# A change to a kernel

A Trainium2 kernel in Tile. Each change is traced through the code before it is run; then its result is given, and at the end why.

## The inputs

From the reference program:

~~~python
D_MODEL = 1024
BATCH = 1
SEQ = 1024
DEPTH = 1
MEM_LEN = 256
HEAD_DIM = 64
NSA_HEADS = 16
NSA_KV_GROUPS = 4
NSA_HPG = NSA_HEADS // NSA_KV_GROUPS
CMP_LEN = 32
CMP_STRIDE = 16
CMP_HIDDEN = 256
SEL_BLOCK = 64
SEL_TOPK = 8
WINDOW = 512
Q_BLOCK = 128
ROPE_THETA = 500000.0
ROPE_DIM = HEAD_DIM // 4
RNN_WIDTH = D_MODEL
RNN_BLOCKS = 16
RNN_BLOCK_DIM = RNN_WIDTH // RNN_BLOCKS
CONV_WIDTH = 4
RGLRU_C = 8.0
XATTN_HEADS = 4
XATTN_WIDTH = XATTN_HEADS * HEAD_DIM
D_FF = 4 * D_MODEL
N_BRANCHES = 3
RMS_EPS = 1e-6
NSA_Q = NSA_HEADS * HEAD_DIM
NSA_KV = NSA_KV_GROUPS * HEAD_DIM
NSA_GATES = NSA_HEADS * 3
IN_WIDTHS = (NSA_Q, NSA_KV, NSA_KV, NSA_KV, NSA_KV, NSA_KV, NSA_KV, NSA_GATES,
             RNN_WIDTH, RNN_WIDTH, XATTN_WIDTH, N_BRANCHES * D_MODEL)
D_IN = sum(IN_WIDTHS)
kernel_name = "hybrid_nsa_rglru_gated_block"
~~~

The reference program's inputs, by name, type and shape:

~~~text
x: float32 [1, 1024, 1024]
mem: float32 [1, 256, 1024]
g_mix: float32 [1, 1024]
w_in: float32 [1, 1024, 7984]
cmp_pos_k: float32 [1, 32, 64]
cmp_pos_v: float32 [1, 32, 64]
w_cmp_k1: float32 [1, 2048, 256]
w_cmp_k2: float32 [1, 256, 64]
w_cmp_v1: float32 [1, 2048, 256]
w_cmp_v2: float32 [1, 256, 64]
conv_w: float32 [1, 4, 1024]
conv_b: float32 [1, 1024]
w_rg_a: float32 [1, 16, 64, 64]
b_rg_a: float32 [1, 1024]
w_rg_i: float32 [1, 16, 64, 64]
b_rg_i: float32 [1, 1024]
rg_lambda: float32 [1, 1024]
g_mem: float32 [1, 1024]
w_mem_kv: float32 [1, 1024, 512]
w_xo: float32 [1, 256, 1024]
w_o: float32 [1, 1024, 1024]
g_mlp: float32 [1, 1024]
w_up: float32 [1, 1024, 4096]
w_down: float32 [1, 4096, 1024]
g_final: float32 [1024]
~~~

## The kernel

This version passes the check below. Parts that the changes do not touch are left out, as marked.

~~~python
from contextlib import ExitStack
import numpy as np
import concourse.bass as bass
import concourse.tile as tile
from concourse import mybir
from concourse.masks import make_identity
F32 = mybir.dt.float32
F32R = mybir.dt.float32r
BF16 = mybir.dt.bfloat16
AF = mybir.ActivationFunctionType
OP = mybir.AluOpType
AX = mybir.AxisListType
PSUM = bass.MemoryType.PSUM
DRAM = bass.MemoryType.DRAM
P = 128
S = 1024
D = 1024
KC = D // P
M = 256
G = 4
HPG = 4
HD = 64
NQ = S // P
NCMP = 63
FF = 4096
BIG = 1.0e30
NEG = -3.0e38
EPS = 1e-6
GROUP_CHUNK = 0
KV_CHUNK = 12
QX_CHUNK = 16
RNN_CHUNK = 18
N_CHUNKS = 58
EARLY = 6.0
MIX = 1.5
def seq(gens):
    for g in gens:
        yield from g
class Weave:
    def __init__(self, fill):
        self.fill, self.done, self.wait = fill, set(), None
        self.cost_lead = self.cost_fill = 0.0
        self.open = True
    def lead(self, gen, ratio):
        for item in gen:
            if isinstance(item, str):
                self.done.add(item)
                continue
            self.cost_lead += item * ratio
            while self.open and self.cost_fill < self.cost_lead:
                if not self.step():
                    break
    def step(self):
        if self.wait is not None and self.wait not in self.done:
            return False
        self.wait = None
        item = next(self.fill, None)
        if item is None:
            self.open = False
        elif isinstance(item, str):
            self.wait = item
        else:
            self.cost_fill += item
        return True
    def drain(self):
        while self.open:
            assert self.step(), self.wait
def body(tc, A, out):
    nc = tc.nc
    act, dve, pool, pe = nc.scalar, nc.vector, nc.gpsimd, nc.tensor
    dma = nc.sync.dma_start
    with ExitStack() as top:
        const = top.enter_context(tc.tile_pool(name="const", bufs=1))
        dram = top.enter_context(tc.tile_pool(name="dram", bufs=1, space=DRAM))
        big = top.enter_context(tc.tile_pool(name="big", bufs=1))
        w4 = top.enter_context(tc.tile_pool(name="w4", bufs=1))
        def actT(dt, name):
            return [[big.tile([P, 4, 512], dt, name=name, tag="ut", bufs=8) for _ in range(2)] for _ in range(2)]
        def cols(t, k, c0, w):
            return t[k // 4][c0 // 512][:, k % 4, c0 % 512:c0 % 512 + w]
        def rw(name, dt=F32, shape=(P, S)):
            return w4.tile(list(shape), dt, name=name, tag="rw", bufs=6)
        def half(name, dt=F32):
            return w4.tile([P, 512], dt, name=name, tag="rh", bufs=2)
        def half2(name, dt=F32):
            return w4.tile([P, 512], dt, name=name, tag="rs", bufs=2)
        def st(name, dt=F32, shape=(P, S)):
            return w4.tile(list(shape), dt, name=name, tag="st", bufs=2)
        xts = []
        for t in range(NQ):
            if t < 6:
                xt = rw("xn")
            else:
                xt = w4.tile([P, D], F32, name="xn", tag=("whi", "wlo")[t - 6], bufs=2)
            dma(xt, A["x"][t * P:(t + 1) * P, :])
            xts.append(xt)
        def load_const(name, shape):
            t = const.tile(shape, F32, name="c_" + name)
            dma(t, A[name])
            return t
        ident = const.tile([P, P], F32, name="ident")
# ... lines 102 to 114 left out
        gates = const.tile([P, NQ, 48], F32, name="gates")
        cp = const.tile([P, KC], F32, name="cp")
        cn = const.tile([P, KC], F32, name="cn")
        cn2 = const.tile([P, KC], F32, name="cn2")
        KCA = const.tile([P, G, 64], F32R, name="KCA")
        KCB = const.tile([P, G, 64], F32R, name="KCB")
        VC = const.tile([64, G, P], F32R, name="VC")
        q_hi = dram.tile([G, 6, HD, S], F32, name="q_hi")
        q_lo = dram.tile([G, 6, HD, S], F32, name="q_lo")
        v_d = dram.tile([2, G, P, NQ, P], F32, name="v_d")
        kv_d = dram.tile([2, 256, S], F32, name="kv_d")
        x_hi = dram.tile([4, HD, S + M], F32, name="x_hi")
        x_lo = dram.tile([4, HD, S + M], F32, name="x_lo")
        vm_d = dram.tile([P, 8, P], F32, name="vm_d")
        ox_d = dram.tile([2, P, S], F32, name="ox_d")
        yx_d = dram.tile([KC, P, S], F32, name="yx_d")
        yn_d = dram.tile([KC, P, S], F32, name="yn_d")
        yr_d = dram.tile([KC, P, S], F32, name="yr_d")
        tn_d = dram.tile([KC, P, S], F32, name="tn_d")
        y_d = [dram.tile([KC, P, 512], F32, name=f"y_d{x}") for x in range(2)]
        def soft_plus(pl):
            def t(n):
                return pl.tile([P, KC], F32, name=n, bufs=1)
# ... lines 138 to 155 left out
        def rms_scale(src, junk):
            ss = const.tile([P, 1], F32, name="rms_ss", bufs=4)
            act.activation(junk, src, AF.Square, accum_out=ss)
            r = const.tile([P, 1], F32, name="rms_r", bufs=4)
            dve.tensor_scalar(r, ss, 1.0 / D, EPS, OP.mult, OP.add)
            act.activation(r, r, AF.Sqrt)
            dve.reciprocal(r, r)
            return r
        def split(hi, lo, src, hi_eng=None, lo_eng=None):
            if hi_eng is dve:
                dve.tensor_copy(hi, src)
            else:
                act.activation(hi, src, AF.Copy)
            (lo_eng or dve).tensor_tensor(lo, src, hi, OP.subtract)
        def mm3(ps, sh, sl, mh, ml, first, last):
            pe.matmul(ps, sh, mh, start=first, stop=False)
            pe.matmul(ps, sh, ml, start=False, stop=False)
            pe.matmul(ps, sl, mh, start=False, stop=last)
        def load_split(src, shape):
            raw = w4.tile(shape, F32, name="wraw", tag="wraw", bufs=2)
            dma(raw, src)
            hi = w4.tile(shape, F32R, name="whi", tag="whi", bufs=2)
            lo = w4.tile(shape, F32R, name="wlo", tag="wlo", bufs=2)
            split(hi, lo, raw, lo_eng=pool)
            return hi, lo
        psum = top.enter_context(tc.tile_pool(name="psum", bufs=1, space=PSUM))
        with ExitStack() as mid:
            def ps_g():
                return psum.tile([P, 512], F32, name="psg", tag="psg", bufs=2)
            def ps_t():
                return psum.tile([P, 512], F32, name="pst", tag="pst", bufs=2)
            def ps_o():
                return psum.tile([P, 512], F32, name="pso", tag="pso", bufs=1)
            def ps_s():
                return psum.tile([P, 512], F32, name="pss", tag="pss", bufs=3)
# ... lines 191 to 204 left out
            def tok_dst(th, tl, j):
                def f(kh):
                    js = slice((j % 4) * P, (j % 4) * P + P)
                    return th[kh][j // 4][:, :, js], tl[kh][j // 4][:, :, js]
                return f
            uh = actT(F32R, "uh")
            ul = actT(F32R, "ul")
            def z_chunk(ci, halves=(0, 1)):
                wh, wl = load_split(A["wz"][ci], [P, KC, P])
                for hf in halves:
                    ps = ps_g()
                    for k in range(KC):
                        mm3(ps, wh[:, k, :], wl[:, k, :], cols(uh, k, hf * 512, 512), cols(ul, k, hf * 512, 512), k == 0, k == KC - 1)
                    yield hf, ps
            with tc.tile_pool(name="e0", bufs=1) as e0:
                gmix = e0.tile([P, D], F32, name="gmix")
                dma(gmix, A["g_mix"].unsqueeze(0).broadcast_to([P, D]))
                for j in range(NQ):
                    xn = e0.tile([P, D], F32, name="xnj", bufs=3)
                    norm_transposed(xts[j], xn, (gmix[:, :512], gmix[:, 512:]), tok_dst(uh, ul, j))
                soft_plus(e0)
                mh = e0.tile([P, KC, M], F32R, name="mh")
                ml = e0.tile([P, KC, M], F32R, name="ml")
                gmem = e0.tile([P, D], F32, name="gmem")
                dma(gmem, A["g_mem"].unsqueeze(0).broadcast_to([P, D]))
                mts = []
                for t in range(2):
                    xt = e0.tile([P, D], F32, name="mn", bufs=2)
                    dma(xt, A["mem"][t * P:(t + 1) * P, :])
                    mts.append(xt)
                def kv_raw(kv):
                    for ch in range(2):
                        zt = rw("zkv")
                        for hf, ps in z_chunk(KV_CHUNK + kv * 2 + ch):
                            act.activation(zt[:, hf * 512:hf * 512 + 512], ps, AF.Copy)
                        dma(kv_d[kv, ch * P:(ch + 1) * P, :], zt)
                kv_raw(0)
                kv_raw(1)
                for t in range(2):
                    xn = e0.tile([P, D], F32, name="xnj", bufs=3)
                    norm_transposed(mts[t], xn, (gmem[:, :512], gmem[:, 512:]), lambda kh: (mh[:, 4 * kh:4 * kh + 4, t * P:(t + 1) * P],
                                                                  ml[:, 4 * kh:4 * kh + 4, t * P:(t + 1) * P]))
                for ch in range(2):
# ... lines 248 to 251 left out
                    kh = e0.tile([P, M], F32R, name="kh", bufs=2)
                    kl = e0.tile([P, M], F32R, name="kl", bufs=2)
# ... lines 254 to 256 left out
                VM = e0.tile([P, 8, P], F32R, name="VM")
# ... lines 258 to 271 left out
            def gelu2(dst, t, z):
                act.activation(t, z, AF.Square)
                dve.tensor_scalar(t, t, 0.044715, 1.0, OP.mult, OP.add)
                dve.tensor_tensor(t, t, z, OP.mult)
                act.activation(t, t, AF.Tanh, scale=float(np.sqrt(2.0 / np.pi)))
                dve.scalar_tensor_tensor(dst, t, 1.0, z, OP.add, OP.mult)
            with tc.tile_pool(name="e1", bufs=1) as e1:
                rope_c = e1.tile([48, S], F32, name="rope_c")
                dma(rope_c, A["rope_c"])
                rope_s = e1.tile([48, S], F32, name="rope_s")
                dma(rope_s, A["rope_s"])
                def group_proj(g):
                    z0, z1 = rw("z0"), rw("z1")
                    for i, z in ((0, z0), (1, z1)):
                        for hf, ps in z_chunk(GROUP_CHUNK + 3 * g + i):
                            act.activation(z[:, hf * 512:hf * 512 + 512], ps, AF.Copy)
                            yield 5.2
                    for hf in range(2):
                        cs = slice(hf * 512, hf * 512 + 512)
                        t = [e1.tile([48, 512], F32, name=f"rt{i}", bufs=2) for i in range(3)]
                        pool.tensor_tensor(t[0], z0[0:48, cs], rope_c[:, cs], OP.mult)
                        dve.tensor_tensor(t[1], z1[0:48, cs], rope_s[:, cs], OP.mult)
                        pool.tensor_tensor(t[2], z0[0:48, cs], rope_s[:, cs], OP.mult)
                        dve.tensor_tensor(z0[0:48, cs], t[0], t[1], OP.subtract)
                        dve.tensor_tensor(t[0], z1[0:48, cs], rope_c[:, cs], OP.mult)
                        dve.tensor_tensor(z1[0:48, cs], t[0], t[2], OP.add)
                    def store(i, zh, zl):
                        for dst, s in ((q_hi, zh.bitcast(F32)), (q_lo, zl.bitcast(F32))):
                            if i < 2:
                                dma(dst[g, :, 8 * i:8 * i + 8, :], s[0:48])
                                dma(dst[g, 0:5, 16 + 16 * i:32 + 16 * i, :], s[48:128])
                            else:
                                dma(dst[g, 0:5, 48:64, :], s[0:80])
                                dma(dst[g, 5, 16:64, :], s[80:128])
                    for i, z in ((0, z0), (1, z1)):
                        zh, zl = rw("zh", F32R), rw("zl", F32R)
                        split(zh, zl, z)
                        store(i, zh, zl)
                    zh, zl = rw("zh", F32R), rw("zl", F32R)
                    for hf, ps in z_chunk(GROUP_CHUNK + 3 * g + 2):
                        sl = slice(hf * 512, hf * 512 + 512)
                        split(zh[:, sl], zl[:, sl], ps)
                        yield 5.2
                    store(2, zh, zl)
                def q_cross(ch):
                    qh, ql = rw("qxh", F32R), rw("qxl", F32R)
                    for hf, ps in z_chunk(QX_CHUNK + ch):
                        sl = slice(hf * 512, hf * 512 + 512)
                        split(qh[:, sl], ql[:, sl], ps)
                        yield 5.2
                    dma(x_hi[2 * ch:2 * ch + 2, :, :S], qh.bitcast(F32))
                    dma(x_lo[2 * ch:2 * ch + 2, :, :S], ql.bitcast(F32))
                def v_tokens(a):
                    w = [load_split(A["wtok"][a][:, 4 * x:4 * x + 4, :], [P, 4, 280]) for x in range(2)]
                    for j in range(NQ):
                        ps = ps_g()
                        for k in range(KC):
                            wh, wl = w[k // 4]
                            mm3(ps[:, :280], cols(uh, k, j * P, P), cols(ul, k, j * P, P), wh[:, k % 4, :], wl[:, k % 4, :],
                                k == 0, k == KC - 1)
                        vs = e1.tile([P, 4, P], F32R, name="vs", bufs=2)
                        v = ps[:, :256].rearrange("p (b d) -> p b d", d=HD)
                        act.activation(vs[:, :, :HD], v, AF.Copy)
                        dve.tensor_tensor(vs[:, :, HD:], v, vs[:, :, :HD], OP.subtract)
                        gt = gates[:, j, a * 24:(a + 1) * 24]
                        act.activation(gt, ps[:, 256:280], AF.Tanh, scale=0.5)
                        dve.tensor_scalar(gt, gt, 0.5, 0.5, OP.mult, OP.add)
                        for b in range(2):
                            dma(v_d[b, 2 * a:2 * a + 2, :, j, :].rearrange("g p d -> p g d"),
                                vs[:, 2 * b:2 * b + 2].bitcast(F32))
                        yield 2.8
                def compress(kv, w1, w2, posn):
                    pl = e1
                    X = pl.tile([P, G, S], F32, name="X", bufs=1)
# ... lines 346 to 348 left out
                    pos = pl.tile([P, 16], F32, name="pos", bufs=2)
                    dma(pos, A[posn])
                    w2r = pl.tile([P, 2, HD], F32, name="w2r", bufs=2)
                    dma(w2r, A[w2])
                    w2h = pl.tile([P, 2, HD], F32R, name="w2h", bufs=2)
                    w2l = pl.tile([P, 2, HD], F32R, name="w2l", bufs=2)
                    split(w2h, w2l, w2r)
                    NW = G * NCMP
                    hp = [ps_s(), ps_s()]
                    for j in range(16):
# ... lines 359 to 361 left out
                        xh = pl.tile([P, G, NCMP], F32R, name="xh", bufs=3)
                        xl = pl.tile([P, G, NCMP], F32R, name="xl", bufs=3)
# ... lines 364 to 370 left out
                        if j % 4 == 3:
                            yield 1.8
                    hh = pl.tile([P, 2, G, NCMP + 1], F32R, name="hh", bufs=1)
                    hl = pl.tile([P, 2, G, NCMP + 1], F32R, name="hl", bufs=1)
                    for c in range(2):
                        z = pl.tile([P, NW], F32, name="gz", bufs=2)
                        t = pl.tile([P, NW], F32, name="gt", bufs=2)
# ... lines 378 to 382 left out
                    yield 1.8
# ... lines 384 to 388 left out
                    r = pl.tile([64, G, HD], F32, name="cr", bufs=1)
# ... lines 390 to 392 left out
                    yield 1.8
                    if kv == 0:
                        rc = pl.tile([64, 8], F32, name="rcc")
                        dma(rc, A["rope_cc"])
                        rs = pl.tile([64, 8], F32, name="rcs")
# ... lines 398 to 400 left out
                        t = [pl.tile([64, G, 8], F32, name=f"ct{i}") for i in range(4)]
# ... lines 402 to 408 left out
                        yield 1.8
# ... lines 410 to 420 left out
                    yield 1.8
                early = Weave(seq([group_proj(0), group_proj(1), group_proj(2), group_proj(3), q_cross(0), q_cross(1),
# ... lines 423 to 427 left out
            ap = ap_stack.enter_context(tc.tile_pool(name="ap", bufs=1))
            def load_kv(srcs_a, srcs_b, vsrc, shape):
                ka = ap.tile(shape, F32R, name="KA", bufs=2)
                kb = ap.tile(shape, F32R, name="KB", bufs=2)
                for o in (0, 64):
                    dma(ka[o:o + 64].bitcast(F32), srcs_a)
                    dma(kb[o:o + 64].bitcast(F32), srcs_b)
                v = st("V", F32R, (P, NQ, P))
                dma(v[:, :vsrc.shape[1], :].bitcast(F32), vsrc)
                return ka, kb, v
            def load_q(a, b):
                q = ap.tile([P, 4, P], F32R, name="Q", bufs=2)
                dma(q[0:64].bitcast(F32), a)
                dma(q[64:128].bitcast(F32), b)
                return q
            def split_p(pt, rows, w):
                ph = ap.tile([P, 512], F32R, name="ph", bufs=2)
                pw = ap.tile([P, 512], F32R, name="pw", bufs=2)
                act.activation(ph[:rows, :w], pt[:rows, :w], AF.Copy)
                dve.tensor_tensor(pw[:rows, :w], pt[:rows, :w], ph[:rows, :w], OP.subtract)
                return ph, pw
            def fold_out(po):
                tmp = ap.tile([64, 512], F32, name="otmp", bufs=1)
                yo = ap.tile([64, 512], F32, name="yo", bufs=1)
                act.activation(tmp, po[64:128], AF.Copy)
                dve.tensor_tensor(yo, po[0:64], tmp, OP.add)
                return yo
            def cross():
                ka, kb, vm = load_kv(x_hi[:, :, S:].rearrange("h d m -> d h m"),
                                     x_lo[:, :, S:].rearrange("h d m -> d h m"), vm_d, [P, 4, M])
                for h in range(4):
                    for hf in range(2):
                        cs = slice(hf * 512, hf * 512 + 512)
                        q = load_q(x_hi[h, :, cs].rearrange("d (t q) -> d t q", q=P),
                                   x_lo[h, :, cs].rearrange("d (t q) -> d t q", q=P))
                        E = ap.tile([P, 4, M], F32, name="xE", tag="E", bufs=6)
                        st = ap.tile([P, 8], F32, name="xst", bufs=2)
                        for tt in range(2):
                            ps = ps_s()
                            for t in range(2):
                                o = ps[:, t * M:(t + 1) * M]
                                pe.matmul(o, q[:, 2 * tt + t, :], ka[:, h, :], start=True, stop=False)
                                pe.matmul(o, q[:, 2 * tt + t, :], kb[:, h, :], start=False, stop=True)
                            pv = ps.rearrange("p (t m) -> p t m", m=M)
                            m2 = st[:, 2 * tt:2 * tt + 2]
                            dve.tensor_reduce(m2, pv, AX.X, OP.max)
                            dve.tensor_scalar(m2, m2, -0.125, None, OP.mult)
                            for t in range(2):
                                c = 2 * tt + t
                                act.activation(E[:, c, :], pv[:, t, :], AF.Exp, bias=st[:, c:c + 1], scale=0.125,
                                               accum_out=st[:, 4 + c:5 + c])
                        dve.reciprocal(st[:, 4:8], st[:, 4:8])
                        for t in range(4):
                            dve.tensor_scalar(E[:, t, :], E[:, t, :], st[:, 4 + t:5 + t], None, OP.mult)
                        yield 0.9
                        po = ps_o()
                        for m in range(2):
                            pt = ps_t()
                            for t in range(4):
                                pe.transpose(pt[:, t * P:(t + 1) * P], E[:, t, m * P:(m + 1) * P], ident)
                            for i, x in enumerate(split_p(pt, P, 512)):
                                pe.matmul(po, vm[:, 4 * m + h, :], x, start=m + i == 0, stop=m + i == 2)
                        r0 = (h % 2) * 64
                        dma(ox_d[h // 2, r0:r0 + 64, cs], fold_out(po))
                        yield 1.8
                oh, ol = [], []
                for k in range(2):
                    raw = w4.tile([P, S], F32, name="oraw", tag="wraw", bufs=2)
                    dma(raw, ox_d[k])
                    a = ap.tile([P, S], F32R, name="oxh", tag="E", bufs=6)
                    b = ap.tile([P, S], F32R, name="oxl", tag="E", bufs=6)
                    split(a, b, raw)
                    oh.append(a)
                    ol.append(b)
                for c in range(KC):
                    wh, wl = load_split(A["w_xo"][c], [P, 2, P])
                    for hf in range(2):
                        cs = slice(hf * 512, hf * 512 + 512)
                        ps = ps_g()
                        for k in range(2):
                            mm3(ps, wh[:, k, :], wl[:, k, :], oh[k][:, cs], ol[k][:, cs], k == 0, k == 1)
                        yx = half2("yx")
                        act.activation(yx, ps, AF.Copy)
                        dma(yx_d[c, :, cs], yx)
                    yield 2.6
                yield "cross"
            def attn_group(g, units):
                nk = (units[-1] + 1) * P
                KV = [load_kv(q_hi[g, 4 + b, :, :nk], q_lo[g, 4 + b, :, :nk], v_d[b, g][:, :nk // P, :], [P, nk])
                      for b in range(2)]
                pending, held = [], []
                def flush():
                    while pending:
                        yield from pending.pop(0)
                for i in units:
# ... lines 523 to 533 left out
                    cS = ap.tile([P, 4, 64], F32, name="cS", bufs=2)
                    cE = ap.tile([P, 4, 64], F32, name="cE", bufs=1)
                    st = ap.tile([P, 8], F32, name="cst", bufs=2)
# ... lines 537 to 548 left out
                    if i >= 4:
                        ns = 2 * nb
                        hs = ap.tile([P, 2, 64], F32, name="hs", bufs=1)
# ... lines 552 to 554 left out
                        im = ap.tile([P, 16], F32, name="im", bufs=1)
                        rp = ap.tile([P, 16], F32, name="rp", bufs=1)
                        m8 = ap.tile([P, 8], F32, name="m8", bufs=1)
# ... lines 558 to 565 left out
                        smask = ap.tile([P, S], BF16, name="smask", bufs=1)
# ... lines 567 to 572 left out
                    yield 0.9
                    def cmp_out(unit=unit, cS=cS, wc=wc):
                        pt = ps_t()
                        for h in range(HPG):
                            pe.transpose(pt[:wc, h * P:(h + 1) * P], cS[:, h, :wc], ident)
                        ps = split_p(pt, wc, 512)
                        def pv():
                            unit["po"] = ps_o()
                            for n, m in enumerate(ps):
                                pe.matmul(unit["po"], VC[:wc, g, :], m[:wc], start=n == 0, stop=False)
                        held.append(pv)
                        if len(held) > 1:
                            held.pop(0)()
                        yield 0.9
                    def sub_out(Es, V, k0, n, p, last, unit=unit):
                        for b in range(0, n, 2):
                            bs = min(2, n - b)
                            pt = ps_t()
                            for x in range(bs):
                                for hh in range(2):
                                    c = (2 * x + hh) * P
                                    pe.transpose(pt[:, c:c + P], Es[hh][:, (b + x) * P:(b + x + 1) * P], ident)
                            ph, pw = split_p(pt, P, bs * 256)
                            def pv(b=b, bs=bs, ph=ph, pw=pw):
                                po = unit["po"][:, p * 256:(p + 1) * 256]
                                for m in (ph, pw):
                                    for x in range(bs):
                                        fin = last and b + x == n - 1 and m is pw
                                        pe.matmul(po, V[:, k0 + b + x, :], m[:, x * 256:x * 256 + 256],
                                                  start=False, stop=fin)
                            held.append(pv)
                            if len(held) > 1:
                                held.pop(0)()
                            yield 0.434 * bs
                    def finish(unit=unit, ts=ts):
                        while held:
                            held.pop(0)()
                        yo = fold_out(unit["po"])
                        dma(yn_d[2 * g:2 * g + 2].rearrange("c (e d) t -> d (c e) t", d=HD)[:, :, ts],
                            yo.rearrange("d (h q) -> d h q", q=P))
                        yield 0.0
                    subs = [(1, 0), (1, 1), (0, 0), (0, 1)]
                    for si, (br, p) in enumerate(subs):
# ... lines 616 to 620 left out
                        sx = ap.tile([P, 8], F32, name="sx", bufs=4)
                        Es = []
                        for hh in range(2):
                            E = ap.tile([P, S], F32, name="E", tag="E", bufs=6)
# ... lines 625 to 646 left out
                        yield 0.217 * n
# ... lines 648 to 657 left out
            def rnn_main(c):
                xr, xc, xh, xl, r, gi = W0, W1, W2, W3, W4, W5
                pool.memset(xr[:, 0:3], 0.0)
                for hf, ps in z_chunk(RNN_CHUNK + c):
                    act.activation(xr[:, 3 + hf * 512:3 + hf * 512 + 512], ps, AF.Copy)
                    yield 5.2
                wr = ap.tile([P, 2, P], F32, name="gwr", bufs=1)
# ... lines 665 to 668 left out
                wh = ap.tile([P, 2, P], F32R, name="gwh", bufs=1)
                wl = ap.tile([P, 2, P], F32R, name="gwl", bufs=1)
                split(wh, wl, wr)
                dve.tensor_scalar(xc, xr[:, 0:S], convw[:, c, 0:1], convb[:, c:c + 1], OP.mult, OP.add)
                for k in range(1, 4):
                    dve.scalar_tensor_tensor(xc, xr[:, k:k + S], convw[:, c, k:k + 1], xc, OP.mult, OP.add)
                split(xh, xl, xc, hi_eng=dve, lo_eng=pool)
                yield 0.0
                gr = W0[:, 0:S]
                for hf, ps in z_chunk(RNN_CHUNK + 8 + c):
                    act.activation(gr[:, hf * 512:hf * 512 + 512], ps, AF.Copy)
                    yield 5.2
# ... lines 681 to 698 left out
                yield 2.6
# ... lines 700 to 707 left out
                for hf, ps in z_chunk(RNN_CHUNK + 24 + c):
                    cs = slice(hf * 512, hf * 512 + 512)
# ... lines 710 to 712 left out
                    yield 5.2
                yield "cross"
                for hf, ps in z_chunk(RNN_CHUNK + 32 + c):
                    cs = slice(hf * 512, hf * 512 + 512)
# ... lines 717 to 723 left out
                    yield 5.2
            def gate_n(c):
                for hf, ps in z_chunk(RNN_CHUNK + 16 + c):
                    t = half("gm")
                    act.activation(t, ps, AF.Tanh, scale=0.5)
                    dma(tn_d[c, :, hf * 512:hf * 512 + 512], t)
                    yield 5.2
            def merge_gates(c, halves=(0, 1)):
                yield f"attn{c // 2}0"
                for hf in halves:
                    cs = slice(hf * 512, hf * 512 + 512)
                    y = half2("y")
                    dma(y, yr_d[c, :, cs])
                    n = half2("yn")
                    dma(n, yn_d[c, :, cs])
                    t = half("tn")
                    dma(t, tn_d[c, :, cs])
                    dve.scalar_tensor_tensor(n, t, 1.0, n, OP.add, OP.mult)
                    pool.tensor_tensor(y, y, n, OP.add)
                    dma(y_d[hf][c], y)
                    yield 0.0
            order = [gate_n(c) for c in range(KC)]
            for c in range(KC):
                order.append(rnn_main(c))
                if c in (3, 5):
                    order += [merge_gates(c - 3), merge_gates(c - 2)]
                if c == 7:
                    order[-1:-1] = [merge_gates(4), merge_gates(5)]
            mix = Weave(seq(order))
# ... lines 753 to 755 left out
            ap_stack.close()
            wo_stack = mid.enter_context(ExitStack())
            op = wo_stack.enter_context(tc.tile_pool(name="wo", bufs=1))
            woh = op.tile([P, KC, D], F32R, name="woh")
            wol = op.tile([P, KC, D], F32R, name="wol")
            def load_wo():
                for k in range(KC):
                    raw = rw("woraw")
                    dma(raw, A["w_o"][k * P:(k + 1) * P, :])
                    split(woh[:, k, :], wol[:, k, :], raw, lo_eng=pool)
                    yield
# ... lines 767 to 774 left out
            def out_proj():
                for j in range(NQ):
                    ts = slice(j * P, (j + 1) * P)
                    yh = w4.tile([P, KC, P], F32R, name="yh", tag="whi", bufs=2)
                    yl = w4.tile([P, KC, P], F32R, name="yl", tag="wlo", bufs=2)
# ... lines 780 to 785 left out
                    h.append(rw("h") if j < 6 else w4.tile([P, D], F32, name="h", tag="wraw", bufs=2))
# ... lines 787 to 810 left out
        with ExitStack() as late:
            mp = late.enter_context(tc.tile_pool(name="ml", bufs=1))
            NB = 2
            NBLK = FF // P // NB
            for fb in range(NBLK):
                wu, ah, al, dh, dl = [], [], [], [], []
                for f in range(NB):
# ... lines 818 to 820 left out
                    wh = w4.tile([P, KC, P], F32R, name="uh2", tag="whi", bufs=2)
                    wl = w4.tile([P, KC, P], F32R, name="ul2", tag="wlo", bufs=2)
                    split(wh, wl, raw, lo_eng=pool)
                    wu.append((wh, wl))
                    ah.append(mp.tile([P, S], F32R, name="ah", tag="ah", bufs=4))
                    al.append(mp.tile([P, S], F32R, name="al", tag="al", bufs=4))
# ... lines 827 to 829 left out
                for f, hf in order:
# ... lines 831 to 834 left out
                    r = mp.tile([P, 512], F32, name="relu", bufs=2)
# ... lines 836 to 839 left out
                for f in range(NB):
# ... lines 841 to 843 left out
                    d_h = mp.tile([P, D], F32R, name="dh", tag="dh", bufs=3)
                    d_l = mp.tile([P, D], F32R, name="dl", tag="dl", bufs=3)
# ... lines 846 to 848 left out
                if fb == NBLK - 1:
                    gf = mp.tile([P, D], F32, name="gf", tag="gf", bufs=1)
# ... lines 851 to 868 left out
    cols = []
# ... lines 870 to 887 left out
def _rope(pos, n):
    inv = (1.0 / (np.float32(500000.0) ** (np.arange(0, 16, 2, dtype=np.float32) / np.float32(16)))).astype(np.float32)
    ang = pos.astype(np.float32)[:, None] * inv[None, :]
    return np.cos(ang).astype(np.float32), np.sin(ang).astype(np.float32)
def _constants():
# ... lines 893 to 913 left out
    return {
        "npad": npad, "floor": floor,
        "rope_c": np.ascontiguousarray(np.tile(c.T, (6, 1))), "rope_s": np.ascontiguousarray(np.tile(s.T, (6, 1))),
# ... lines 917 to 921 left out
    cols, tok = _chunk_columns()
    def chunked(w):
        k, n = w.shape
        return w.reshape(k // P, P, n // P, P).transpose(2, 1, 0, 3)
    def vec(v):
        return v.reshape(KC, P).T
# ... lines 928 to 951 left out
def kernel(**inputs):
    import concourse.bacc as bacc
    from concourse.bass_utils import run_bass_kernel_spmd
    arrays = _layout(inputs)
    nc = bacc.Bacc("TRN2", target_bir_lowering=False, num_devices=1)
    A = {n: nc.dram_tensor("in_" + n, a.shape, mybir.dt.from_np(a.dtype), kind="ExternalInput").ap()
         for n, a in arrays.items()}
    out = nc.dram_tensor("out", (S, D), F32, kind="ExternalOutput").ap()
    with tile.TileContext(nc) as tc:
        body(tc, A, out)
    r = run_bass_kernel_spmd(nc, [{"in_" + n: a for n, a in arrays.items()}], core_ids=[0])
    return r.results[0]["out"].reshape(1, S, D)
~~~

## The check

Each version is built for the chip and then run in the instruction-level simulator with its race detector on. The run must end, and the outputs must be finite and agree with the reference within bounds. A version can fail by a data race, a semaphore race, a deadlock, NaN or inf, wrong values, a read of memory that it has not written, or a refusal by the build. The simulator fills memory that was never written with NaN and refuses most reads of bytes that still belong to an earlier tile. Tile gives a tile its slot at its first write; tiles of one tag take their slots in the order in which the code first writes them, while other ready work may be reordered; a deadlock over slots is found when the kernel is built.

## Change 1, to the kernel above

~~~diff
--- before.py
+++ after.py
@@ -32,42 +32,59 @@
 RNN_CHUNK = 18
 N_CHUNKS = 58
 EARLY = 6.0
-MIX = 1.5
+MIX = 1.2
+PIN = True
 def seq(gens):
     for g in gens:
         yield from g
+class TensorQueue:
+    def __init__(self, tc):
+        self.tc, self.cost, self.pinned = tc, 0.0, False
+    def _add(self, ins, cols):
+        self.cost += cols / 2400.0 + 0.0025
+        if self.pinned:
+            self.tc.keep_in_program_order(ins)
+    def matmul(self, out, w, x, start, stop):
+        n = 1
+        for d in out.shape[1:]:
+            n *= d
+        self._add(self.tc.nc.tensor.matmul(out, w, x, start=start, stop=stop), n)
+    def transpose(self, out, x, ident):
+        self._add(self.tc.nc.tensor.transpose(out, x, ident), 256)
 class Weave:
-    def __init__(self, fill):
-        self.fill, self.done, self.wait = fill, set(), None
-        self.cost_lead = self.cost_fill = 0.0
+    def __init__(self, pe, fill):
+        self.pe, self.fill, self.done, self.wait = pe, fill, set(), None
+        self.ahead = 0.0
         self.open = True
     def lead(self, gen, ratio):
-        for item in gen:
+        while True:
+            c = self.pe.cost
+            item = next(gen, self)
+            if item is self:
+                return
             if isinstance(item, str):
                 self.done.add(item)
-                continue
-            self.cost_lead += item * ratio
-            while self.open and self.cost_fill < self.cost_lead:
-                if not self.step():
-                    break
+            self.ahead += (self.pe.cost - c) * ratio
+            while self.open and self.ahead > 0 and self.step():
+                pass
     def step(self):
         if self.wait is not None and self.wait not in self.done:
             return False
+        c = self.pe.cost
         self.wait = None
-        item = next(self.fill, None)
-        if item is None:
+        item = next(self.fill, self)
+        if item is self:
             self.open = False
         elif isinstance(item, str):
             self.wait = item
-        else:
-            self.cost_fill += item
+        self.ahead -= self.pe.cost - c
         return True
     def drain(self):
         while self.open:
             assert self.step(), self.wait
 def body(tc, A, out):
     nc = tc.nc
-    act, dve, pool, pe = nc.scalar, nc.vector, nc.gpsimd, nc.tensor
+    act, dve, pool, pe = nc.scalar, nc.vector, nc.gpsimd, TensorQueue(tc)
     dma = nc.sync.dma_start
     with ExitStack() as top:
         const = top.enter_context(tc.tile_pool(name="const", bufs=1))
@@ -209,12 +226,27 @@
                 return f
             uh = actT(F32R, "uh")
             ul = actT(F32R, "ul")
-            def z_chunk(ci, halves=(0, 1)):
-                wh, wl = load_split(A["wz"][ci], [P, KC, P])
-                for hf in halves:
+            plan = []
+            ready = {}
+            def load_ahead():
+                if plan and plan[0] not in ready:
+                    ready[plan[0]] = load_split(A["wz"][plan[0]], [P, KC, P])
+            def z_chunk(ci, fine=True):
+                if plan:
+                    assert plan[0] == ci
+                    load_ahead()
+                    plan.pop(0)
+                    wh, wl = ready.pop(ci)
+                    load_ahead()
+                else:
+                    wh, wl = load_split(A["wz"][ci], [P, KC, P])
+                for hf in (0, 1):
                     ps = ps_g()
                     for k in range(KC):
-                        mm3(ps, wh[:, k, :], wl[:, k, :], cols(uh, k, hf * 512, 512), cols(ul, k, hf * 512, 512), k == 0, k == KC - 1)
+                        mm3(ps, wh[:, k, :], wl[:, k, :], cols(uh, k, hf * 512, 512), cols(ul, k, hf * 512, 512),
+                            k == 0, k == KC - 1)
+                        if fine and k % 2 and k < KC - 1:
+                            yield None, None
                     yield hf, ps
             with tc.tile_pool(name="e0", bufs=1) as e0:
                 gmix = e0.tile([P, D], F32, name="gmix")
@@ -235,7 +267,7 @@
                 def kv_raw(kv):
                     for ch in range(2):
                         zt = rw("zkv")
-                        for hf, ps in z_chunk(KV_CHUNK + kv * 2 + ch):
+                        for hf, ps in z_chunk(KV_CHUNK + kv * 2 + ch, False):
                             act.activation(zt[:, hf * 512:hf * 512 + 512], ps, AF.Copy)
                         dma(kv_d[kv, ch * P:(ch + 1) * P, :], zt)
                 kv_raw(0)
@@ -284,8 +316,11 @@
                     z0, z1 = rw("z0"), rw("z1")
                     for i, z in ((0, z0), (1, z1)):
                         for hf, ps in z_chunk(GROUP_CHUNK + 3 * g + i):
+                            if ps is None:
+                                yield
+                                continue
                             act.activation(z[:, hf * 512:hf * 512 + 512], ps, AF.Copy)
-                            yield 5.2
+                            yield
                     for hf in range(2):
                         cs = slice(hf * 512, hf * 512 + 512)
                         t = [e1.tile([48, 512], F32, name=f"rt{i}", bufs=2) for i in range(3)]
@@ -309,16 +344,22 @@
                         store(i, zh, zl)
                     zh, zl = rw("zh", F32R), rw("zl", F32R)
                     for hf, ps in z_chunk(GROUP_CHUNK + 3 * g + 2):
+                        if ps is None:
+                            yield
+                            continue
                         sl = slice(hf * 512, hf * 512 + 512)
                         split(zh[:, sl], zl[:, sl], ps)
-                        yield 5.2
+                        yield
                     store(2, zh, zl)
                 def q_cross(ch):
                     qh, ql = rw("qxh", F32R), rw("qxl", F32R)
                     for hf, ps in z_chunk(QX_CHUNK + ch):
+                        if ps is None:
+                            yield
+                            continue
                         sl = slice(hf * 512, hf * 512 + 512)
                         split(qh[:, sl], ql[:, sl], ps)
-                        yield 5.2
+                        yield
                     dma(x_hi[2 * ch:2 * ch + 2, :, :S], qh.bitcast(F32))
                     dma(x_lo[2 * ch:2 * ch + 2, :, :S], ql.bitcast(F32))
                 def v_tokens(a):
@@ -339,7 +380,7 @@
                         for b in range(2):
                             dma(v_d[b, 2 * a:2 * a + 2, :, j, :].rearrange("g p d -> p g d"),
                                 vs[:, 2 * b:2 * b + 2].bitcast(F32))
-                        yield 2.8
+                        yield
                 def compress(kv, w1, w2, posn):
                     pl = e1
                     X = pl.tile([P, G, S], F32, name="X", bufs=1)
@@ -369,7 +410,7 @@
                                 xh.rearrange("p g n -> p (g n)"), xl.rearrange("p g n -> p (g n)"),
                                 j == 0, j == 15)
                         if j % 4 == 3:
-                            yield 1.8
+                            yield
                     hh = pl.tile([P, 2, G, NCMP + 1], F32R, name="hh", bufs=1)
                     hl = pl.tile([P, 2, G, NCMP + 1], F32R, name="hl", bufs=1)
                     for c in range(2):
@@ -380,7 +421,7 @@
                         v = z.rearrange("p (g n) -> p g n", n=NCMP)
                         act.activation(hh[:, c, :, :NCMP], v, AF.Copy)
                         dve.tensor_tensor(hl[:, c, :, :NCMP], v, hh[:, c, :, :NCMP], OP.subtract)
-                    yield 1.8
+                    yield
                     po = ps_t()
                     for g in range(G):
                         for c in range(2):
@@ -390,7 +431,7 @@
                     pool.memset(r, 0.0)
                     act.activation(r[:NCMP], po[:NCMP, :G * HD].rearrange("p (g d) -> p g d", d=HD), AF.Copy,
                                    scale=0.5)
-                    yield 1.8
+                    yield
                     if kv == 0:
                         rc = pl.tile([64, 8], F32, name="rcc")
                         dma(rc, A["rope_cc"])
@@ -406,7 +447,7 @@
                         dve.tensor_tensor(t[3], x1, rs, OP.mult)
                         dve.tensor_tensor(x1, t[0], t[1], OP.subtract)
                         dve.tensor_tensor(x2, t[2], t[3], OP.add)
-                        yield 1.8
+                        yield
                         pk = ps_t()
                         for g in range(G):
                             pe.transpose(pk[:64, g * 64:(g + 1) * 64], r[:, g, :], ident[:64, :64])
@@ -418,8 +459,8 @@
                     else:
                         act.activation(VC[:, :, :HD], r, AF.Copy)
                         dve.tensor_tensor(VC[:, :, HD:], r, VC[:, :, :HD], OP.subtract)
-                    yield 1.8
-                early = Weave(seq([group_proj(0), group_proj(1), group_proj(2), group_proj(3), q_cross(0), q_cross(1),
+                    yield
+                early = Weave(pe, seq([group_proj(0), group_proj(1), group_proj(2), group_proj(3), q_cross(0), q_cross(1),
                                    v_tokens(0), v_tokens(1)]))
                 early.lead(seq([compress(0, "w_cmp_k1", "w_cmp_k2", "pos_k"),
                                 compress(1, "w_cmp_v1", "w_cmp_v2", "pos_v")]), EARLY)
@@ -479,7 +520,7 @@
                         dve.reciprocal(st[:, 4:8], st[:, 4:8])
                         for t in range(4):
                             dve.tensor_scalar(E[:, t, :], E[:, t, :], st[:, 4 + t:5 + t], None, OP.mult)
-                        yield 0.9
+                        yield
                         po = ps_o()
                         for m in range(2):
                             pt = ps_t()
@@ -489,7 +530,7 @@
                                 pe.matmul(po, vm[:, 4 * m + h, :], x, start=m + i == 0, stop=m + i == 2)
                         r0 = (h % 2) * 64
                         dma(ox_d[h // 2, r0:r0 + 64, cs], fold_out(po))
-                        yield 1.8
+                        yield
                 oh, ol = [], []
                 for k in range(2):
                     raw = w4.tile([P, S], F32, name="oraw", tag="wraw", bufs=2)
@@ -509,7 +550,7 @@
                         yx = half2("yx")
                         act.activation(yx, ps, AF.Copy)
                         dma(yx_d[c, :, cs], yx)
-                    yield 2.6
+                    yield
                 yield "cross"
             def attn_group(g, units):
                 nk = (units[-1] + 1) * P
@@ -570,7 +611,7 @@
                         sel_mask = smask[:, :nb * P]
                     else:
                         sel_mask = wmask[:, 640 - nb * P:]
-                    yield 0.9
+                    yield
                     def cmp_out(unit=unit, cS=cS, wc=wc):
                         pt = ps_t()
                         for h in range(HPG):
@@ -583,7 +624,7 @@
                         held.append(pv)
                         if len(held) > 1:
                             held.pop(0)()
-                        yield 0.9
+                        yield
                     def sub_out(Es, V, k0, n, p, last, unit=unit):
                         for b in range(0, n, 2):
                             bs = min(2, n - b)
@@ -603,14 +644,14 @@
                             held.append(pv)
                             if len(held) > 1:
                                 held.pop(0)()
-                            yield 0.434 * bs
+                            yield
                     def finish(unit=unit, ts=ts):
                         while held:
                             held.pop(0)()
                         yo = fold_out(unit["po"])
                         dma(yn_d[2 * g:2 * g + 2].rearrange("c (e d) t -> d (c e) t", d=HD)[:, :, ts],
                             yo.rearrange("d (h q) -> d h q", q=P))
-                        yield 0.0
+                        yield
                     subs = [(1, 0), (1, 1), (0, 0), (0, 1)]
                     for si, (br, p) in enumerate(subs):
                         k0, n, mask = ((0, nb, sel_mask), (i + 1 - wb, wb, wmask[:, 640 - wb * P:]))[br]
@@ -644,7 +685,7 @@
                         dve.tensor_tensor(sx[:, 4:6], sx[:, 4:6], gts[:, 2 * p:2 * p + 2, 1 + br], OP.mult)
                         dve.tensor_scalar(Es[0][:, :nw], Es[0][:, :nw], sx[:, 4:5], None, OP.mult)
                         act.activation(Es[1][:, :nw], Es[1][:, :nw], AF.Copy, scale=sx[:, 5:6])
-                        yield 0.217 * n
+                        yield
                         yield from flush()
                         if si == 0:
                             pending.append(cmp_out())
@@ -659,8 +700,11 @@
                 xr, xc, xh, xl, r, gi = W0, W1, W2, W3, W4, W5
                 pool.memset(xr[:, 0:3], 0.0)
                 for hf, ps in z_chunk(RNN_CHUNK + c):
+                    if ps is None:
+                        yield
+                        continue
                     act.activation(xr[:, 3 + hf * 512:3 + hf * 512 + 512], ps, AF.Copy)
-                    yield 5.2
+                    yield
                 wr = ap.tile([P, 2, P], F32, name="gwr", bufs=1)
                 pool.memset(wr, 0.0)
                 for i, n in enumerate(("w_rg_a", "w_rg_i")):
@@ -673,11 +717,14 @@
                 for k in range(1, 4):
                     dve.scalar_tensor_tensor(xc, xr[:, k:k + S], convw[:, c, k:k + 1], xc, OP.mult, OP.add)
                 split(xh, xl, xc, hi_eng=dve, lo_eng=pool)
-                yield 0.0
+                yield
                 gr = W0[:, 0:S]
                 for hf, ps in z_chunk(RNN_CHUNK + 8 + c):
+                    if ps is None:
+                        yield
+                        continue
                     act.activation(gr[:, hf * 512:hf * 512 + 512], ps, AF.Copy)
-                    yield 5.2
+                    yield
                 for i, (dst, b) in enumerate(((r, ba), (gi, bi))):
                     for hf in range(2):
                         cs = slice(hf * 512, hf * 512 + 512)
@@ -696,7 +743,7 @@
                     pool.tensor_tensor(gi[:, cs], gi[:, cs], tau, OP.mult)
                 hs = gi
                 dve.tensor_tensor_scan(hs, r, gi, 0.0, OP.mult, OP.add)
-                yield 2.6
+                yield
                 t = W1
                 act.activation(t, gr, AF.Square)
                 dve.tensor_scalar(t, t, 0.044715, 1.0, OP.mult, OP.add)
@@ -706,13 +753,19 @@
                 y = W5
                 pool.tensor_tensor(y, gr, hs, OP.mult)
                 for hf, ps in z_chunk(RNN_CHUNK + 24 + c):
+                    if ps is None:
+                        yield
+                        continue
                     cs = slice(hf * 512, hf * 512 + 512)
                     t = half("gm")
                     act.activation(t, ps, AF.Tanh, scale=0.5)
                     dve.scalar_tensor_tensor(y[:, cs], t, 1.0, y[:, cs], OP.add, OP.mult)
-                    yield 5.2
+                    yield
                 yield "cross"
                 for hf, ps in z_chunk(RNN_CHUNK + 32 + c):
+                    if ps is None:
+                        yield
+                        continue
                     cs = slice(hf * 512, hf * 512 + 512)
                     s = half2("ysrc")
                     dma(s, yx_d[c, :, cs])
@@ -721,13 +774,16 @@
                     dve.scalar_tensor_tensor(t, t, 1.0, s, OP.add, OP.mult)
                     pool.tensor_tensor(y[:, cs], y[:, cs], t, OP.add)
                     dma(yr_d[c, :, cs], y[:, cs])
-                    yield 5.2
+                    yield
             def gate_n(c):
                 for hf, ps in z_chunk(RNN_CHUNK + 16 + c):
+                    if ps is None:
+                        yield
+                        continue
                     t = half("gm")
                     act.activation(t, ps, AF.Tanh, scale=0.5)
                     dma(tn_d[c, :, hf * 512:hf * 512 + 512], t)
-                    yield 5.2
+                    yield
             def merge_gates(c, halves=(0, 1)):
                 yield f"attn{c // 2}0"
                 for hf in halves:
@@ -741,18 +797,22 @@
                     dve.scalar_tensor_tensor(n, t, 1.0, n, OP.add, OP.mult)
                     pool.tensor_tensor(y, y, n, OP.add)
                     dma(y_d[hf][c], y)
-                    yield 0.0
-            order = [gate_n(c) for c in range(KC)]
+                    yield
+            order = []
             for c in range(KC):
-                order.append(rnn_main(c))
+                order += [gate_n(c), rnn_main(c)]
+                plan += [RNN_CHUNK + 8 * x + c for x in (2, 0, 1, 3, 4)]
                 if c in (3, 5):
                     order += [merge_gates(c - 3), merge_gates(c - 2)]
                 if c == 7:
-                    order[-1:-1] = [merge_gates(4), merge_gates(5)]
-            mix = Weave(seq(order))
+                    order[-2:-2] = [merge_gates(4), merge_gates(5)]
+            pe.pinned = PIN
+            load_ahead()
+            mix = Weave(pe, seq(order))
             mix.lead(cross(), MIX)
             for g in range(G):
                 mix.lead(attn_group(g, range(NQ)), MIX)
+            pe.pinned = False
             ap_stack.close()
             wo_stack = mid.enter_context(ExitStack())
             op = wo_stack.enter_context(tc.tile_pool(name="wo", bufs=1))
~~~

### Trace

Step 1. The diff, in its order.
- Constants: `MIX` 1.5 to 1.2, `PIN = True`.
- `TensorQueue`: wraps matmul and transpose, adds a cost, and when pinned calls `keep_in_program_order(ins)`.
- `Weave`: steps by measured cost in `ahead` instead of yielded numbers.
- `pe` becomes a `TensorQueue`.
- `z_chunk`: takes weights from `ready`, loads the next planned chunk early (tags `wraw`, `whi`, `wlo`, bufs=2 each), and yields `None, None` at k=1,3,5 (tag `psg`).
- `kv_raw`: passes `False`.
- `group_proj`, `q_cross`, `rnn_main`, `gate_n`: skip items whose ps is None; bare yields everywhere.
- `order` interleaves `gate_n(c)` with `rnn_main(c)`; `plan` lists the chunks; the merge insertion moves to -2; pinning is on around `mix`.

Step 2. Does the new generator protocol lose work? `next(gen, self)` returns the Weave itself only at exhaustion, and a bare yield gives None, which is not a string. Costs are taken from `pe.cost` before and after, so a None item still counts. The `while ... self.step(): pass` loop leaves on a blocked wait. In `z_chunk`, k=1,3,5 yield None and k=7 falls to `yield hf, ps`. Each consumer tests `if ps is None`, so none reads a half-accumulated bank, and `kv_raw` passes `fine=False`. Closed.

Step 3. Does `plan` match the calls? For c=0 the plan is 18+16=34, 18, 26, 42, 50. `gate_n(0)` asks `RNN_CHUNK + 16 + c` = 34; `rnn_main(0)` asks 18, 26, 42, 50. For c=7 it is 41, 25, 33, 49, 57, the last below N_CHUNKS = 58. The assert holds on each trip. `plan` is empty during e0 and e1, so those callers take the else branch.

Step 4. Is a gate merged before its DRAM rows exist? At c=3, `merge_gates(0)` and `merge_gates(1)` follow `rnn_main(3)`, so `tn_d[0]` and `tn_d[1]` are already written. At c=7, `order[-2:-2]` puts merges 4 and 5 ahead of `gate_n(7)`, `rnn_main(7)`; their rows come from c=4 and 5. Some of the lines following `mix.lead` are left out. The reordering itself shows no missing producer.

Step 5. PSUM under fine interleaving: chunk hf holds one `psg` slot while cross uses the other. Cross's next `ps_g()` can take the slot that its own `act.activation(yx, ps, AF.Copy)` frees. An open group and a cross group sit in different bank-sized tiles, so `start=True` in one does not clear the other's bits: the Trainium skill's PSUM page limits the clearing on trn2 to the bank written. Closed.

Step 6. How many `whi` slots are held in the middle of a chunk? On entering chunk ci, `wh, wl = ready.pop(ci)` keeps one pair, and the following `load_ahead()` writes the next pair. Tag `whi` has bufs=2, as has `wlo`. So from a chunk's entry to its final matmul both slots of each tag are occupied. Popping the Python dictionary releases no slot; later matmuls still read the tile.

Step 7. Who else takes those tags during the weave? `cross()` has `wh, wl = load_split(A["w_xo"][c], [P, 2, P])`, so `whi` and `wlo` again. In the earlier version a partly emitted chunk held one slot, and the w_xo pairs cycled through the other. Is the fill in the middle of a chunk when w_xo trip 0 is emitted?

Step 8. Cost by hand. A 512-column matmul costs 512/2400 + 0.0025 = 0.2158, a 256-column one 0.1092.
- One cross attention trip: 8 score matmuls, 0.873; 8 transposes, 0.873; 4 PV matmuls, 0.863. Total 2.610.
- Eight trips (h 0..3, hf 0..1): 20.88, times 1.2 = 25.06.
- One fill step: two k, six matmuls, 1.295. A chunk is 8 such steps, 10.36.
- 25.06 / 1.295 = 19.35, so 20 costed steps have run: 8 for chunk 34, 8 for chunk 18, 4 for chunk 26. The bare yield after `split(xh, xl, xc, ...)` costs nothing.

The fill is therefore inside chunk 26 with hf=0 emitted and the 24 matmuls of hf=1 still to come. It has not reached `yield "cross"`, which lies after chunk 42.

Step 9. State at w_xo c=0: `whi` slots hold chunk 26 (24 readers not yet emitted) and chunk 42 (all 48 readers not yet emitted), `wlo` the same. The first write of the w_xo pair comes after that of 42 in code order, so it cannot take 42's slot earlier. It needs a release, and the nearest is that of chunk 26, which depends on its hf=1 matmuls.

Step 10. Could the scheduler run those 24 matmuls first? Their weights and `uh`/`ul` are present. But `pe.pinned = PIN` is set before the weave, so each matmul goes through `self.tc.keep_in_program_order(ins)`. Under the meaning of that name, the 12 w_xo matmuls of c=0 precede the hf=1 matmuls of chunk 26 on the tensor queue. The ring is then:
- w_xo matmul waits for the split that writes its `whi`;
- that write waits for the release of chunk 26's `whi`;
- that release waits for the hf=1 matmuls;
- those are pinned behind the w_xo matmul.

No timing breaks it, since the emission order is fixed by Python and the slots by bufs=2.

Step 11. Does `wraw` offer another way? Its readers are the splits, not the matmuls. The raw tile of w_xo can land, but its split still has no destination. Later trips add nothing: a step size of 1.295 against 12 × 0.2158 × 1.2 = 3.11 per w_xo trip would leave the fill in mid chunk again.

Step 12. Weighing. Protocol, plan order and PSUM groups close. The slot ring at w_xo c=0 is independent of the schedule, given that the pinning call keeps tensor instructions in emission order; the Trainium skill does not say how that call behaves. No read of stale weights is expected, since the slot wait guards the tile. The forecast is that the build finds a deadlock over `whi`/`wlo` slots.

Verdict before the run: it deadlocks (chance of passing: 6 in 100).

### Result

The version deadlocked.

~~~text
DeadlockException: Deadlock detected!
Tile gwr_5960 (needed by I-5961, InstMemset from kernel.py::709) is waiting for a slot of tag 'gwr' (without tag= or offset=, a tile's tag is its name) of pool 'ap' (bufs=1); all of that tag's slots are held by gwr_4676.
Tile gwh_4682 (needed by I-4684, InstActivation from kernel.py::185) is waiting for a slot of tag 'gwh' (without tag= or offset=, a tile's tag is its name) of pool 'ap' (bufs=1); all of that tag's slots are held by gwh_3409.
Tile Q_4284 (needed by I-4285, InstDMACopy from kernel.py::481) is waiting for a slot of tag 'Q' (without tag= or offset=, a tile's tag is its name) of pool 'ap' (bufs=2); all of that tag's slots are held by Q_3920, Q_4081.
Tile KA_6695 (needed by I-6697, InstDMACopy from kernel.py::474) is waiting for a slot of tag 'KA' (without tag= or offset=, a tile's tag is its name) of pool 'ap' (bufs=2); all of that tag's slots are held by KA_3904, KA_3912.
Tile KB_6696 (needed by I-6698, InstDMACopy from kernel.py::475) is waiting for a slot of tag 'KB' (without tag= or offset=, a tile's tag is its name) of pool 'ap' (bufs=2); all of that tag's slots are held by KB_3905, KB_3913.
Tile V_6701 (needed by I-6702, InstDMACopy from kernel.py::477) is waiting for a slot of tag 'st' of pool 'w4' (bufs=2); all of that tag's slots are held by V_3910, V_3918.
Tile whi_3521 (needed by I-3523, InstActivation from kernel.py::185) is waiting for a slot of tag 'whi' (without tag= or offset=, a tile's tag is its name) of pool 'w4' (bufs=2); all of that tag's slots are held by whi_3151, whi_3421.
Tile wraw_3635 (needed by I-3636, InstDMACopy from kernel.py::193) is waiting for a slot of tag 'wraw' (without tag= or offset=, a tile's tag is its name) of pool 'w4' (bufs=2); all of that tag's slots are held by wraw_3519, wraw_3558.
If the tiles on a line above must be live at the same time, raise bufs= for their tag or give some of them another tag.
  line 1020, in kernel: with tile.TileContext(nc) as tc:
~~~

## Trying a fix

Steps 6 to 10 found it: likely `whi_3151` is chunk 26, `whi_3421` chunk 42 and waiting `whi_3521` the first w_xo pair. A repair can take w_xo off the look-ahead's tags; `E` has two spare slots beside the four held by `oh` and `ol`.

~~~diff
--- before.py
+++ after.py
@@ -542,5 +542,9 @@
                     ol.append(b)
                 for c in range(KC):
-                    wh, wl = load_split(A["w_xo"][c], [P, 2, P])
+                    raw = w4.tile([P, 2, P], F32, name="wxraw", tag="wraw", bufs=2)
+                    dma(raw, A["w_xo"][c])
+                    wh = ap.tile([P, 2, P], F32R, name="wxh", tag="E", bufs=6)
+                    wl = ap.tile([P, 2, P], F32R, name="wxl", tag="E", bufs=6)
+                    split(wh, wl, raw, lo_eng=pool)
                     for hf in range(2):
                         cs = slice(hf * 512, hf * 512 + 512)
~~~

Only chunks then take `whi` and `wlo` during the weave, and each new pair waits for a chunk whose matmuls are all emitted earlier. In `E`, four operand tiles plus one w_xo pair make exactly six; the next pair waits for 12 earlier matmuls. The tile size, 1 KiB, fits the 4 KiB slot, so no space is added. `wraw` stays shared, but its splits can now finish. The remaining risk is a ring through left-out lines. Chance of passing: 82 in 100.

The patched version passed the check.

The run confirms that taking w_xo off `whi` and `wlo` ends the deadlock: the version now builds and passes in the simulator. It was not run on a chip. The patch cures the fault: prefetch and pinning stay, and no matmul is moved. Only one w_xo pair is held at a time, since `oh`, `ol` and one pair fill tag `E`. Separate tags should also do, if space allows; that was not run. The identity of `whi_3521` stays likely, not printed.

## Why change 1 failed

Under a fixed tensor order, a tile may wait for a slot only if the last tensor readers of the tile it displaces are emitted before any tensor instruction that needs the new tile. The rule follows from the pinning call, the slot counts and the message. Before the change nothing was pinned and no chunk was loaded ahead, so the w_xo pairs had a slot beside a half-emitted chunk.

On a chip. The build stops while the instructions are being ordered, so no program exists and nothing reaches a chip.

The trace in hindsight. The forecast was right, and by the real cause; steps 6 to 10 decided it. Step 10 rested on the meaning of the name `keep_in_program_order`; the deadlock agrees with it. Step 9 miscounts the readers: it counts matmuls, but `mm3` reads the high part twice and the low part once. Of the 24 matmuls of hf=1, 16 read `whi` and 8 read `wlo`; of chunk 42's 48, 32 and 16. The ring does not depend on the count. Step 11's claim that later w_xo trips find the fill in mid chunk is shown for the load of c=1 only. After that trip the fill finishes chunk 26 with about 0.19 of its lead left and runs on into the left-out lines, where gate matmuls of `rnn_main` likely use it up before chunk 42. The claim is a guess from there on and is not needed. Whether the version would build without pinning was not run.

To carry over. When a change pins one engine's instructions to emission order and also prefetches into a rotating tag, list every other stream that takes that tag. At each such allocation, check that the last reader on the pinned engine of the tile it must displace is emitted before any instruction of that engine that needs the new tile.
